# A change to a kernel

A Trainium2 kernel in raw Bass. Each change is traced through the code before it is run; then its result is given, and at the end why.

## The inputs

From the reference program:

~~~python
D_MODEL = 1024
BATCH = 1
SEQ = 256
DEPTH = 2
GRID_W = 64
ROPE_THETA = 10000.0
Q_BLOCK = 128
EPS = 1e-6
GQA_HEADS = 8
GQA_KV_HEADS = 2
GQA_GROUP = GQA_HEADS // GQA_KV_HEADS
GQA_HEAD_DIM = D_MODEL // 16
GQA_Q_W = GQA_HEADS * GQA_HEAD_DIM
GQA_KV_W = GQA_KV_HEADS * GQA_HEAD_DIM
MLA_HEADS = 8
MLA_NOPE_DIM = D_MODEL // 16
MLA_ROPE_DIM = D_MODEL // 32
MLA_V_DIM = D_MODEL // 16
MLA_QK_DIM = MLA_NOPE_DIM + MLA_ROPE_DIM
MLA_Q_RANK = (3 * D_MODEL) // 8
MLA_KV_RANK = D_MODEL // 4
MLA_OUT_W = MLA_HEADS * MLA_V_DIM
D_FF = 4 * D_MODEL
SPLIT_SIZES = (GQA_Q_W, GQA_KV_W, GQA_KV_W, MLA_Q_RANK, MLA_KV_RANK, MLA_ROPE_DIM, 2 * D_MODEL)
IN_W = sum(SPLIT_SIZES)
SPLIT_POINTS = [int(v) for v in np.cumsum(SPLIT_SIZES)[:-1]]
CHUNK = 64
RET_HEADS = 4
RET_DK = 64
RET_DV = 64
RET_THETA = 10000.0
DIFF_HEADS = 4
DIFF_DK = 64
DIFF_DV = 2 * DIFF_DK
ROPE_THETA_2 = 500000.0
ROPE_DIMS = DIFF_DK // 4
GLA_HEADS = 4
GLA_DK = 32
GLA_DV = 64
GLA_RANK = 16
N_GROUPS = 8
def setup_inputs(seed=0):
    out = dict(first_inputs(seed))
    for name, value in second_inputs(seed + 1).items():
        if name != "x":
            out[name + "_2"] = value
    return out
def setup_inputs(seed=0):
    import zlib
    import numpy as np
    out = dict(_drawn_inputs(seed))
    spreads = {}
    factors = {'b_mod_2': 2.992,
     'norm1_g_2': 8.0,
     'norm2_g_2': 5.113,
     'ret_norm_g_2': 8.0,
     'diff_q_g_2': 8.0,
     'diff_k_g_2': 8.0,
     'lam_q1_2': 8.0,
     'lam_k1_2': 8.0,
     'lam_q2_2': 8.0,
     'lam_k2_2': 8.0,
     'diff_sub_g_2': 8.0,
     'gla_w_a2_2': 3.653,
     'gla_b_a_2': 8.0,
     'gla_norm_g_2': 8.0,
     'router_b_2': 3.259}
    for name, (base, spread) in spreads.items():
        noise = np.random.default_rng([zlib.crc32(name.encode()), seed]).standard_normal(out[name].shape)
        drawn = base * np.exp(spread * noise) if base else spread * noise
        out[name] = jnp.asarray(drawn.astype(out[name].dtype))
    for name, factor in factors.items():
        out[name] = (out[name] * factor).astype(out[name].dtype)
    return out
~~~

## The kernel

This version passes the check below. Parts that the changes do not touch are left out, as marked.

~~~python
import math
from contextlib import ExitStack
import numpy as np
import concourse.bass as bass
from concourse import mybir
F32 = mybir.dt.float32
I32 = mybir.dt.int32
U32 = mybir.dt.uint32
ALU = mybir.AluOpType
ACT = mybir.ActivationFunctionType
AX = mybir.AxisListType
DEPTH = 2
# ... lines 13 to 46 left out
class Queue:
    def __init__(self, sem, eng):
        self.sem, self.eng, self.n, self.seen = sem, eng, 0, {}
    def wait(self, *waits):
        for sem, v in flat(waits):
            if self.seen.get(id(sem), 0) < v:
                self.eng.wait_ge(sem, v)
                self.seen[id(sem)] = v
    def do(self, fn, *waits):
        if self.eng is not None:
            self.wait(*waits)
            fn(self.eng).then_inc(self.sem, 1)
        self.n += 1
        return (self.sem, self.n)
    def seq(self, fn, *waits):
        return self.do(fn, self.last(), *waits)
    def last(self):
        return (self.sem, self.n) if self.n else None
# ... lines 65 to 82 left out
def build(nc, d, out):
    with ExitStack() as ctx:
        def sb(name, n, dt=F32):
            return ctx.enter_context(nc.sbuf_tensor("t_" + name, [128, n], dt))
        def sem(name):
            return ctx.enter_context(nc.semaphore(name))
        ring = sb("ring", NSLOT * SLOT)
        X = sb("x", 2048)
# ... lines 91 to 94 left out
        growA = sb("growa", 1024)
        growB = sb("growb", 1024)
# ... lines 97 to 103 left out
        iota = sb("iota", 128)
        tri = sb("tri", 128)
        pow2 = sb("pow2", 32)
# ... lines 107 to 113 left out
        small = sb("small", 512)
        posi = sb("posi", 2, I32)
        idx8 = sb("idx8", 16, U32)
        flags = sb("flags", 34, I32)
        AR = sb("arena", ARENA)
        PS = ctx.enter_context(nc.psum_tensor("ps", [128, 8, 512], F32))
        sems = [sem(n) for n in ("s_vec", "s_act", "s_pe", "s_pool")]
        osems = [sem(n) for n in ("s_vec_more", "s_act_more", "s_pe_more")]
        s_const, s_const2 = sem("s_const"), sem("s_const2")
# ... lines 123 to 128 stand in the diff
            more = [VO, AO, TO]
            regs = [eng.alloc_register(f"{me}_flag{i}") for i in range(3)] if me in "VAT" else None
            def dma(dst, src, s, value, *waits):
                if S.eng is not None:
                    S.wait(*waits)
                    S.eng.dma_start(dst, src).then_inc(s, 16)
                return (s, value)
            def fv(t, off, *dims):
                n = int(np.prod(dims))
                ap = t[:, off:off + n]
                if len(dims) == 2:
                    ap = ap.rearrange("p (a b) -> p a b", a=dims[0])
                elif len(dims) == 3:
                    ap = ap.rearrange("p (a b c) -> p a b c", a=dims[0], b=dims[1])
                elif len(dims) == 4:
                    ap = ap.rearrange("p (a b c e) -> p a b c e", a=dims[0], b=dims[1], c=dims[2])
                return ap
# ... lines 146 to 156 stand in the diff
                for dst, src in ((ropeA, "k_ropea"), (ropeB, "k_ropeb"), (r1, "v_r1"), (ones, "k_ones"),
                                 (iota, "k_iota"), (tri, "k_tri"), (pow2, "k_pow2"), (rb, "v_rb"),
                                 (dmask, "k_dmask"), (gmask, "k_gmask"), (rmask, "k_rmask"), (trig, "k_freq"),
                                 (posi, "v_pos")):
                    n += 16
                    dma(dst[:, :], d[src], s_const2, n)
                n += 16
                return dma(fv(rw, 0, 8, 32), d["router_w_2"].rearrange("(k p) n -> p k n", p=128), s_const2, n)
# ... lines 165 to 168 left out
            def load(pieces):
# ... lines 170 to 172 left out
                for src, o, dims, stride in pieces:
# ... lines 174 to 177 left out
                    tok = dma(dst, src, s_slot[i], counts[i], s.free)
# ... lines 179 to 200 left out
            def mm(e, o, l, r, first, last, **kw):
                return e.matmul(o, l, r, start=first, stop=last, **kw)
            def group(bank, cols, pairs, *waits, parts=slice(0, 128)):
                def fn(e):
                    n = len(pairs)
                    for i, (l, r) in enumerate(pairs):
                        ins = mm(e, bank.ap[parts, cols[0]:cols[1]], l, r, i == 0, i == n - 1)
# ... lines 208 to 229 left out
            def rstd(ss, n, off, inv, *waits):
                o = small[:, off:off + n]
                t = V.seq(lambda e: e.tensor_scalar(o, ss, inv, EPS, ALU.mult, ALU.add), *waits)
                return G.seq(lambda e: e.tensor_tensor(o, o, half[:, 0:n], ALU.pow), t, CONST)
            def everyone():
                return [q.last() for q in (V, A, T, G)]
            banks, upper = Banks(list(range(8))), Banks([4, 5, 6, 7])
            def norm_to_T(gain, shift, xtiles, *waits, mid=None):
                x3, xn3 = fv(X, 0, 2, 1024), fv(XN, 0, 2, 1024)
                done, xtoks = [], {}
                for t in range(2):
# ... lines 241 to 250 stand in the diff
                                                       ALU.pow), v, CONST)
                    v = V.do(lambda e: e.tensor_scalar(xn3[:, t, :], x3[:, t, :], small[:, o + 3:o + 4], None,
                                                       ALU.mult), g, a, V.last())
                    if t and mid:
                        mid(done)
                    for j in range(2):
# ... lines 257 to 262 left out
                        if shift is None or j == 0:
                            tok = V.do(lambda e: e.tensor_tensor(
                                dst, b4, bc(gain[:, 4 * j:4 * j + 4].unsqueeze(2), [128, 4, 128]), ALU.mult),
                                p, waits)
                            b.free = [tok]
                            if shift is not None:
                                tok = V.seq(lambda e: e.tensor_tensor(
                                    dst, dst, bc(shift[:, 4 * j:4 * j + 4].unsqueeze(2), [128, 4, 128]), ALU.add))
# ... lines 271 to 281 left out
            def silu_factor(dst, src, n, *waits):
                a = A.seq(lambda e: e.activation(dst, src, ACT.Exp, scale=-1.0), *waits)
                V.seq(lambda e: e.tensor_scalar(dst, dst, 1.0, None, ALU.add), a)
                return V.seq(lambda e: e.reciprocal(dst, dst))
            cact = small[:, 400:408]
            c_col = cv[:, CV["c"]:CV["c"] + 8]
            silu_factor(small[:, 408:416], c_col, 8, CONST)
            V.seq(lambda e: e.tensor_tensor(cact, c_col, small[:, 408:416], ALU.mult))
# ... lines 290 to 310 left out
            def residual(bk, row, normed, ready, *waits):
                x3 = fv(X, 0, 2, 1024)
                def tile(t):
                    o = 16 + 8 * t
                    r = None
                    if normed:
                        for h in range(2):
                            a = A.do(lambda e: e.activation(fv(XN, 512 * (2 * t + h), 512), bk[2 * t + h].ap,
                                                            ACT.Square, scale=1.0 / 32,
                                                            accum_out=small[:, o + h:o + h + 1]), ready[t], waits)
                        v = V.seq(lambda e: e.tensor_scalar(small[:, o + 2:o + 3], small[:, o:o + 1],
                                                            small[:, o + 1:o + 2], EPS, ALU.add, ALU.add), a)
                        r = G.seq(lambda e: e.tensor_tensor(small[:, o + 3:o + 4], small[:, o + 2:o + 3],
                                                            half[:, 0:1], ALU.pow), v)
                    for h in range(2):
                        b = bk[2 * t + h]
                        tmp = fv(XN, 512 * (2 * t + h), 512)
                        if normed:
                            v = V.do(lambda e: e.scalar_tensor_tensor(
                                tmp, b.ap, small[:, o + 3:o + 4], row[:, h * 512:h * 512 + 512], ALU.mult, ALU.mult),
# ... lines 331 to 338 left out
            def first_part(dst, w, c0, n, ready, phase):
                s, wt, tok = load_cols(w, c0, n)
                b = upper.take()
                p = group(b, (0, n), [(ut[:, k, 0:128], wt[:, k, :]) for k in range(8)], tok, ready)
                x = evac(dst[:, 0, c0:c0 + n], b.ap[:, 0:n], p, phase, eng=A)
                b.free = [x]
                part[c0] = (s, wt, tok, x)
            def project(dst, w, cols, ready, phase=(), between={}):
                toks = []
                for c0, n in cols:
# ... lines 349 to 362 left out
            def read_flags(*waits):
                if regs:
                    q = [q for q in (V, A, T) if q.eng is not None][0]
                    q.wait(*waits)
                    for i in range(2):
                        eng.reg_load(regs[i], flags[0:1, i:i + 1])
            def when_more(e_, r, body):
                before = [q.last() for q in more]
# ... lines 371 to 378 left out
                if r == 1:
                    eng.reg_alu(regs[2], regs[e_ // 16], 1 << (e_ % 16), ALU.bitwise_and)
                    guard = eng.If_cmp(regs[2], 0, "IS_GT")
                else:
                    eng.reg_load(regs[2], flags[0:1, 2 + e_:3 + e_])
# ... lines 384 to 387 left out
                if own[0].n > n0[i]:
                    with eng.Else():
                        own[0].wait(before[i])
                        eng.sem_inc(own[0].sem, own[0].n - n0[i])
                own[0].seen, main[0].seen = seen
            def small_load(dst, src, *waits):
                i = misc[0] % 12
                misc[0] += 1
                return dma(dst, src, s_misc[i], 16 * ((misc[0] + 11) // 12), *waits)
            def rowb(t, off, n, shape):
                ap = t[:, off:off + n]
                for _ in range(len(shape) - 2):
                    ap = ap.unsqueeze(1)
                return bc(ap, shape)
            def angles(*waits):
                pf = small[:, 124:126]
# ... lines 404 to 408 left out
                V.seq(lambda e: e.tensor_tensor(ang, bc(pf.unsqueeze(2), [128, 2, 40]), fv(trig, 0, 2, 40), ALU.mult))
# ... lines 410 to 420 left out
                V.seq(lambda e: e.tensor_scalar(R4[:, 1, :, :], ang, math.pi / 2, None, ALU.add))
                rint(N4, R4, inv, MAGIC)
                for part in (TWO_PI_HI, TWO_PI_LO):
                    V.seq(lambda e, part=part: e.scalar_tensor_tensor(
# ... lines 425 to 431 stand in the diff
                ph = everyone()
                z = fv(AR, 0, 2, 1440)
                R = norm_to_T(cv[:, CV["pre_mix", l]:CV["pre_mix", l] + 8], None, xtiles, CONST, ph_ut,
                              mid=lambda r: first_part(z, d["w_in"][l], 0, 512, r, ph))
                ph = everyone()
# ... lines 437 to 446 left out
                Zt = project(z, d["w_in"][l], [(0, 512), (512, 512), (1024, 416)], R, ph)
                if l == 0:
                    CONST2 = load_constants()
                negb = small[:, 32:48]
                bg = CV["b_gate", l]
                vnb = V.seq(lambda e: e.tensor_scalar(negb, cv[:, bg:bg + 16], -1.0, None, ALU.mult), ph)
                gexp = []
                for c in range(4):
                    s, wt, tok = load_cols(d["w_in"][l], 1440 + 512 * c, 512)
                    for j in range(2):
# ... lines 457 to 461 left out
                        for jj in range(2):
                            m = 4 * c + 2 * j + jj
                            a = A.do(lambda e, b=b, jj=jj, m=m: e.activation(
                                gT[:, m, :], b.ap[:, 256 * jj:256 * jj + 256], ACT.Exp, scale=-1.0,
                                bias=negb[:, m:m + 1]), p, ph, vnb)
# ... lines 467 to 474 left out
                st = fv(small, 64, 2, 12)
                V.seq(lambda e: e.tensor_reduce(st[:, :, 0:10], t1.rearrange("p t (h d) -> p t h d", d=64), AX.X, ALU.add))
# ... lines 477 to 485 left out
                g = G.seq(lambda e: e.tensor_tensor(small[:, 64:88], small[:, 64:88], half[:, 0:24], ALU.pow), v)
                z4 = z[:, :, 0:640].rearrange("p t (h d) -> p t h d", d=64)
                V.seq(lambda e: e.tensor_tensor(z4, z4, bc(st[:, :, 0:10].unsqueeze(3), [128, 2, 10, 64]), ALU.mult), g)
# ... lines 489 to 493 left out
                V.seq(lambda e: e.tensor_tensor(t14, z4, bc(cosA.unsqueeze(2), [128, 2, 10, 64]), ALU.mult))
                for t in range(2):
# ... lines 496 to 498 left out
                    for f in range(2):
                        V.seq(lambda e, z5=z5, o5=o5, s5=s5, f=f: e.tensor_tensor(
                            o5[:, :, :, f, :], z5[:, :, :, 1 - f, :],
                            bc(s5[:, :, f, :].unsqueeze(1), [128, 10, 2, 16]), ALU.mult))
                vq = V.seq(lambda e: e.tensor_tensor(z[:, :, 0:640], t1, t2, ALU.add))
                for kv in range(2):
                    vk = V.seq(lambda e, kv=kv: e.tensor_copy(
                        kd[:, :, kv, :, :], bc(z[:, :, 512 + 64 * kv:576 + 64 * kv].unsqueeze(2), [128, 2, 2, 64])))
                def gate_share(m, n):
                    V.seq(lambda e: e.tensor_scalar(gT[:, m:m + n, :], gT[:, m:m + n, :], 1.0, None, ALU.add),
                          gexp[m // 4])
                    V.seq(lambda e: e.reciprocal(gT[:, m:m + n, :], gT[:, m:m + n, :]))
# ... lines 511 to 516 left out
                def rope_b(x4, tmp, nh, *waits, ts=(0, 1)):
# ... lines 518 to 520 left out
                    V.seq(lambda e: e.tensor_tensor(ta[:, sl], x4[:, sl], bc(cosB[:, sl, :].unsqueeze(2),
                                                                             [128, len(ts), nh, 32]), ALU.mult), *waits)
                    for t in ts:
                        for b2 in range(2):
                            for f in range(2):
                                o, i = 16 * b2 + 8 * f, 16 * b2 + 8 * (1 - f)
                                V.seq(lambda e, t=t, o=o, i=i: e.tensor_tensor(
                                    tb[:, t, :, o:o + 8], x4[:, t, :, i:i + 8],
                                    bc(sinB[:, t, o:o + 8].unsqueeze(1), [128, nh, 8]), ALU.mult))
                    return V.seq(lambda e: e.tensor_tensor(x4[:, sl], ta[:, sl], tb[:, sl], ALU.add))
                vkr = rope_b(z[:, :, 1408:1440].unsqueeze(2), SC, 1)
                V.seq(lambda e: e.tensor_copy(kc[:, 0, :, 64:96], bc(z[:, 0, 1408:1440].unsqueeze(1), [128, 8, 32])))
                vkc = V.seq(lambda e: e.tensor_copy(kc[:, 1, :, 64:96], bc(z[:, 1, 1408:1440].unsqueeze(1), [128, 8, 32])))
# ... lines 534 to 599 left out
                def attn_a(h, mla, turned_):
# ... lines 601 to 614 left out
                    P = P2.take()
                    for t in range(2):
                        a = A.do(lambda e, t=t: e.activation(P.ap[:, t, :], s3[:, t, :], ACT.Exp, scale=scale,
                                                             bias=small[:, o + 2 + t:o + 3 + t],
                                                             accum_out=small[:, o + 4 + t:o + 5 + t]), v, P.free, start)
# ... lines 620 to 675 left out
                gr = small_load(growA[:, :], bc(d["post_mix_g"][l:l + 1, :], [128, 1024]), ph)
# ... lines 677 to 686 left out
                xtiles = residual(bk, growA, True, ready, gr)
                if stop == ("mix", l):
                    break
                ph = everyone()
# ... lines 691 to 699 left out
                R = norm_to_T(cv[:, CV["pre_ffn", l]:CV["pre_ffn", l] + 8], None, xtiles, T.last(), mid=first_up)
                ph = everyone()
# ... lines 702 to 739 left out
                for c in range(8):
# ... lines 741 to 749 left out
                    if c == 4:
                        gr = small_load(growA[:, :], bc(d["post_ffn_g"][l:l + 1, :], [128, 1024]), start)
# ... lines 752 to 757 left out
                xtiles, ph_ut = residual(bk, growA, True, ready, gr), T.last()
# ... lines 759 to 761 left out
            for l in range(DEPTH):
                if stop and stop[0] in ("mix", "ffn"):
                    break
                ph = everyone()
                lam_init = 0.8 - 0.6 * math.exp(-0.3 * l)
                mc = 48 * l
                Ac = small[:, 128:144]
                V.seq(lambda e: e.scalar_tensor_tensor(Ac[:, 0:8], modc[:, mc + 8:mc + 16], 1.0,
                                                       cv[:, CV["norm1", l]:CV["norm1", l] + 8], ALU.add, ALU.mult), ph)
                v = V.seq(lambda e: e.scalar_tensor_tensor(Ac[:, 8:16], modc[:, mc + 32:mc + 40], 1.0,
                                                           cv[:, CV["norm2", l]:CV["norm2", l] + 8], ALU.add, ALU.mult))
                rr2 = small_load(r2[:, :], d["v_r2"][l], ph)
# ... lines 774 to 780 stand in the diff
                S1 = SA + 4608
                gq, gk = fv(AR, SA, 256), fv(AR, SA + 256, 256)
                E8, Q8 = fv(AR, SA + 512, 8, 256), fv(AR, SA + 2560, 8, 256)
                lam = small[:, 144:152]
                neglam = lam[:, 5:6]
                dd = z2[:, :, 1024:2048]
                d4 = dd.rearrange("p t (h d) -> p t h d", d=64)
                rr, rT = fv(XN, 0, 2, 512), fv(XN, 1024, 4, 256)
                got = {}
                def gate_diag(c0, tmp):
                    dg = fv(AR, tmp, 8, 128)
                    return V.seq(lambda e: e.tensor_tensor(dg, bc(ident[:, :].unsqueeze(1), [128, 8, 128]),
                                                        bc(modc[:, c0:c0 + 8].unsqueeze(2), [128, 8, 128]), ALU.mult),
                              ph)
                def gate_row(dst, tmp, v):
                    for n in range(2):
                        b = banks.take()
                        p = group(b, (0, 512), [(ones[:, 0:128], fv(AR, tmp + 512 * n, 512))], v)
                        b.free = [evac(dst[:, 512 * n:512 * n + 512], b.ap, p, ph, eng=A)]
                    return p
                def rotate(xa, xb, oa, ob, tmps, cos, sin, shape, *waits):
                    for o, x, c in ((tmps[0], xa, cos), (tmps[1], xb, sin), (tmps[2], xa, sin), (tmps[3], xb, cos)):
                        V.seq(lambda e, o=o, x=x, c=c: e.tensor_tensor(o, x, bc(c.unsqueeze(2), shape), ALU.mult), *waits)
                    V.seq(lambda e: e.tensor_tensor(oa, tmps[0], tmps[1], ALU.subtract))
                    return V.seq(lambda e: e.tensor_tensor(ob, tmps[2], tmps[3], ALU.add))
                def silu_gate(g, tmp, x):
                    silu_factor(tmp, g, 0, x, V.last())
                    return V.seq(lambda e: e.tensor_tensor(g, g, tmp, ALU.mult))
                def gla_prep(x):
# ... lines 810 to 812 left out
                    p = turn([(b.ap[:, w * 256 + t * 128:w * 256 + t * 128 + 128],
                               z2[:, t, 2560 + 128 * w:2688 + 128 * w], 128) for w in range(2) for t in range(2)],
                             b.free, x)
                    evac(gq, b.ap[:, 0:256], p, ph, eng=A, scale=32 ** -0.5)
                    b.free = [evac(gk, b.ap[:, 256:512], p, ph, eng=A)]
                    b = banks.take()
                    p = turn([(b.ap[0:16, t * 128:t * 128 + 128], z2[:, t, 3072:3088], 128) for t in range(2)], b.free)
                    x = evac(gaT, b.ap[0:16, 0:256], p, ph, eng=A)
# ... lines 821 to 824 left out
                    v = V.seq(lambda e: e.tensor_scalar(la, b.ap[:, 0:256], cv[:, gb:gb + 1], None, ALU.add), p, ph)
# ... lines 826 to 833 left out
                    for i, w in enumerate((64, 32, 16, 8, 4, 2, 1, 128)):
                        g3 = GG.rearrange("p (n w) -> p n w", w=2 * w)
                        o3 = E8[:, i, :].rearrange("p (n w) -> p n w", w=2 * w)
                        V.seq(lambda e, g3=g3, o3=o3, w=w: e.tensor_tensor(
                            o3, g3, bc(g3[:, :, w - 1:w], [128, 128 // w, 2 * w]), ALU.subtract))
# ... lines 839 to 841 left out
                    V.seq(lambda e: e.tensor_tensor(Q8, E8, bc(gq.unsqueeze(1), [128, 8, 256]), ALU.mult), a)
                    V.seq(lambda e: e.tensor_tensor(E8, E8, bc(gk.unsqueeze(1), [128, 8, 256]), ALU.mult))
                    got["gla"] = silu_gate(z2[:, :, 3088:3344], fv(AR, S1, 2, 256), x)
                def ret_rotate(x):
                    x5 = z2[:, :, 0:512].rearrange("p t (h f q) -> p t h f q", f=2, q=32)
                    o5 = rr.rearrange("p t (h f q) -> p t h f q", f=2, q=32)
# ... lines 848 to 857 stand in the diff
                        p = turn([(b.ap[:, i * 256 + t * 128:i * 256 + t * 128 + 128],
                                   rr[:, t, (2 * j + i) * 128:(2 * j + i) * 128 + 128], 128)
# ... lines 860 to 865 stand in the diff
                            xl, r2[:, R2[a_]:R2[a_] + 64], r2[:, R2[b_]:R2[b_] + 64], 1.0, 0.0, ALU.mult, ALU.add,
                            lam[:, i:i + 1]), rr2)
                    a = A.seq(lambda e: e.activation(lam[:, 2:4], lam[:, 0:2], ACT.Exp), v)
                    V.seq(lambda e: e.tensor_tensor(lam[:, 4:5], lam[:, 3:4], lam[:, 2:3], ALU.subtract), a)
                    V.seq(lambda e: e.tensor_scalar(neglam, lam[:, 4:5], -lam_init, None, ALU.add))
# ... lines 871 to 878 stand in the diff
                    v = V.seq(lambda e: e.tensor_reduce(ss.rearrange("p (t h) -> p t h", t=2),
                                                        sq.rearrange("p t (h d) -> p t h d", d=64), AX.X, ALU.add))
                    g = rstd(ss, 32, 280, 1.0 / 64, v)
                    r3 = small[:, 280:312].rearrange("p (t h) -> p t h", t=2)
                    V.seq(lambda e: e.tensor_tensor(d4, d4, bc(r3.unsqueeze(3), [128, 2, 16, 64]), ALU.mult), g)
                    for i, nm in enumerate(("dq", "dk")):
                        V.seq(lambda e, i=i, nm=nm: e.tensor_tensor(
                            d4[:, :, 8 * i:8 * i + 8, :], d4[:, :, 8 * i:8 * i + 8, :],
                            rowb(r2, R2[nm], 64, [128, 2, 8, 64]), ALU.mult))
# ... lines 888 to 897 stand in the diff
                    ss = small[:, 160:160 + 2 * H]
                    v = V.seq(lambda e: e.tensor_reduce(ss.rearrange("p (t h) -> p t h", t=2),
                                                        tmp.rearrange("p t (h d) -> p t h d", d=D), AX.X, ALU.add))
                    return rstd(ss, 2 * H, 200, 1.0 / D, v)
                def head_norm(off, H, D, gain, tmp, gate, x):
# ... lines 903 to 905 left out
                    r3 = small[:, 200:200 + 2 * H].rearrange("p (t h) -> p t h", t=2)
                    V.seq(lambda e: e.tensor_tensor(s4, s4, bc(r3.unsqueeze(3), [128, 2, H, D]), ALU.mult), g)
# ... lines 908 to 912 left out
                PA = Turn([fv(AR, S1 + 384 * i, 384) for i in range(3)])
                PB = Turn([fv(AR, S1 + 1152 + 384 * i, 384) for i in range(2)])
                aT2 = Turn([fv(AR, S1 + 1920 + 384 * i, 384) for i in range(2)])
                sc6 = Turn([fv(AR, S1 + 512 * i, 512) for i in range(6)])
                W4 = [fv(AR, MX + o, 384) for o in (256, 640, 1280, 1664)]
# ... lines 918 to 920 left out
                def ret_scores():
                    ws = []
                    for h in range(4):
# ... lines 924 to 930 left out
                        p = T.do(fn, b.free, got["rT"])
                        v = V.do(lambda e: e.tensor_tensor(W4[h], b.ap[:, 0:384], rmask[:, 384 * h:384 * h + 384],
                                                           ALU.mult), p, got["rowA"], got["rowB"])
# ... lines 934 to 936 left out
                def ret_out(ws):
                    for h, v in enumerate(ws):
                        w = W4[h]
                        vv = [z2[:, t, 512 + 64 * h:576 + 64 * h] for t in range(2)]
# ... lines 941 to 948 left out
                def diff_t(h):
                    b = bQ.take()
                    p = turn([(b.ap[:, w * 256 + t * 128:w * 256 + t * 128 + 128],
                               dd[:, t, 512 * w + 128 * h:512 * w + 128 * h + 128], 128)
                              for w in range(2) for t in range(2)], b.free, got["diff"])
# ... lines 954 to 957 left out
                def diff_a(h, qk, x):
                    ps = (PA.take(), PB.take())
                    o = 320 + 16 * (h % 2)
                    for c in range(2):
# ... lines 962 to 968 left out
                        for t, (c0, c1) in enumerate(low):
                            v = V.do(lambda e: e.tensor_tensor_reduce(
                                ps[c].ap[:, c0:c1], b.ap[:, c0:c1], dmask[:, c0:c1], 1.0, -3.0e38, ALU.add, ALU.max,
                                small[:, o + 2 * c + t:o + 2 * c + t + 1]), p, ps[c].free, V.last())
                        b.free = [v]
                    qk.free = [p]
                    v = V.seq(lambda e: e.tensor_scalar(small[:, o + 4:o + 8], small[:, o:o + 4], -0.125, None, ALU.mult))
                    for c in range(2):
                        for t, (c0, c1) in enumerate(low):
                            i = 2 * c + t
                            a = A.do(lambda e: e.activation(
                                ps[c].ap[:, c0:c1], ps[c].ap[:, c0:c1], ACT.Exp, scale=0.125,
                                bias=small[:, o + 4 + i:o + 5 + i], accum_out=small[:, o + 8 + i:o + 9 + i]), v)
                    return ps, a, o
                def diff_n(ps, a, o):
                    V.seq(lambda e: e.reciprocal(small[:, o + 12:o + 16], small[:, o + 8:o + 12]), a)
                    V.seq(lambda e: e.tensor_scalar(small[:, o + 14:o + 16], small[:, o + 14:o + 16], neglam, None,
                                                    ALU.mult))
                    for t, (c0, c1) in enumerate(low):
                        V.seq(lambda e: e.tensor_scalar(
                            ps[0].ap[:, c0:c1], ps[0].ap[:, c0:c1], small[:, o + 12 + t:o + 13 + t], None, ALU.mult))
                        v = V.seq(lambda e: e.scalar_tensor_tensor(
                            ps[0].ap[:, c0:c1], ps[1].ap[:, c0:c1], small[:, o + 14 + t:o + 15 + t], ps[0].ap[:, c0:c1],
# ... lines 992 to 1003 left out
                def diff_b(h, at, x):
                    vv = [z2[:, t, 2048 + 128 * h:2176 + 128 * h] for t in range(2)]
# ... lines 1006 to 1071 left out
                def gla_out(t, lv, pair, res, first):
                    cross = len(lv) == 1
                    def fn(e):
                        for i in range(len(lv)):
                            for j in range(2):
                                h = 2 * pair + j
                                last = cross or (t == 0 and lv[i] == 7)
                                ins = mm(e, og.ap[:, 256 * t + 64 * h:256 * t + 64 * h + 64],
                                         res[j][0].ap[:, 128 * i:128 * i + 128],
                                         z2[:, 0 if cross else t, 2816 + 64 * h:2880 + 64 * h],
                                         first and i == 0 and j == 0, last, skip_group_check=True)
# ... lines 1083 to 1092 left out
                for i, it in enumerate(items):
# ... lines 1094 to 1098 left out
                    if i == 2:
                        r3 = small[:, 200:208].rearrange("p (t h) -> p t h", t=2)
                        V.seq(lambda e: e.tensor_tensor(ds4, ds4, bc(r3.unsqueeze(3), [128, 2, 4, 128]), ALU.mult), g)
# ... lines 1102 to 1115 left out
                vgo = head_norm(768, 4, 64, R2["gla"], fv(XN, 1024, 2, 256), z2[:, :, 3088:3344], x)
# ... lines 1117 to 1134 left out
                xtiles = residual(bk, growA, False, ready)
                if stop == ("b2mix", l):
                    break
                ph = everyone()
                R = norm_to_T(Ac[:, 8:16], modc[:, mc + 24:mc + 32], xtiles, T.last())
                start = everyone()
                acc = fv(AR, 0, 2, 1024)
                gates = fv(AR, 2048, 2, 32)
                sc = fv(AR, 2112, 2, 32)
                bi = fv(AR, 2176, 2, 32)
                t0, t1_ = fv(AR, 2240, 2, 32), fv(AR, 2304, 2, 32)
                p8, m8, w8 = fv(AR, 2368, 6, 2, 8), fv(AR, 2464, 2, 8), fv(AR, 2480, 2, 8)
                xf = fv(AR, 2496, 16)
                ws_ = fv(AR, 2512, 16)
# ... lines 1149 to 1152 left out
                silu_factor(sc, b.ap[:, 0:64].rearrange("p (t e) -> p t e", t=2), 0, p, start)
                b.free = [V.last()]
# ... lines 1155 to 1161 left out
                V.seq(lambda e: e.tensor_tensor(bi, sc, bc(rb[:, :].unsqueeze(1), [128, 2, 32]), ALU.add))
                b4 = bi.rearrange("p t (g e) -> p t g e", e=4)
                for i, (x_, y_) in enumerate(((0, 1), (2, 3), (0, 2), (1, 3), (0, 3), (1, 2))):
# ... lines 1165 to 1169 left out
                for t in range(2):
                    V.seq(lambda e, t=t: e.max(m8[:, t, :], p8[:, 0, t, :]))
                    V.seq(lambda e, t=t: e.max_index(idx8[:, 8 * t:8 * t + 8], m8[:, t, :], p8[:, 0, t, :]))
                    V.seq(lambda e, t=t: e.tensor_copy(xf[:, t:t + 1], idx8[:, 8 * t:8 * t + 1]))
                    V.seq(lambda e, t=t: e.tensor_scalar(xf[:, t:t + 1], xf[:, t:t + 1], 4.0, None, ALU.mult))
                    V.seq(lambda e, t=t: e.tensor_scalar(t0[:, t, :], iota[:, 0:32], xf[:, t:t + 1], 0.0, ALU.subtract,
                                                         ALU.is_ge))
                    V.seq(lambda e, t=t: e.tensor_scalar(t1_[:, t, :], iota[:, 0:32], xf[:, t:t + 1], 3.0, ALU.subtract,
                                                         ALU.is_le))
                V.seq(lambda e: e.tensor_tensor(t0, t0, t1_, ALU.mult))
                V.seq(lambda e: e.tensor_tensor(bi, bi, t0, ALU.mult))
# ... lines 1181 to 1203 stand in the diff
                    mm(e, b.ap[:, 32:64], ones[:, 0:128], sel[:, 0, :], True, False)
                    mm(e, b.ap[:, 32:64], tri[:, :], sel[:, 1, :], False, True)
# ... lines 1206 to 1226 stand in the diff
                turns[0], turns[1] = 0, NSLOT + 1
                SG = Turn([fv(AR, M0, 2, 2, 64)])
                SS = Turn([fv(AR, M0 + 256 + 256 * i, 2, 128) for i in range(2)])
                XG = Turn([fv(AR, M0 + 768 + 1024 * i, 8, 2, 64) for i in range(2)])
# ... lines 1231 to 1243 left out
                def pick(e_, r, t, sg, ss):
                    return (lambda e: e.tensor_scalar(sg[:, t, :], iota[:, 0:64], rk4[:, r, t, e_:e_ + 1], None,
                                                      ALU.is_equal),
                            lambda e: e.tensor_scalar(ss[:, t, :], iota[:, :], rk4[:, r, t, e_:e_ + 1],
                                                      gates[:, t, e_:e_ + 1], ALU.is_equal, ALU.mult))
# ... lines 1249 to 1280 left out
                def scatter(st_, y, first, last):
                    def fn(e):
                        for t, n in ((0, 0), (1, 1), (1, 0), (0, 1)):
                            ins = mm(e, held[2 * t + n].ap, st_[64 * n:64 * n + 64, 128 * t:128 * t + 128],
                                     y[64 * n:64 * n + 64, :], first, last, skip_group_check=True)
# ... lines 1286 to 1289 left out
                def s_pick(e_):
                    sg, ss = SG.take(), (SS.take(), SS.take())
                    vs = []
                    for i in range(2):
                        for t in range(2):
                            f1, f2 = pick(e_ + i, 0, t, sg.ap[:, :, i, :], ss[i].ap)
                            V.do(f1, sg.free, start)
                            v = V.do(f2, ss[i].free, start)
                        vs.append(v)
                    xg = XG.take()
                    return sg, ss, vs, xg, xg.free
# ... lines 1301 to 1324 left out
                def silu_mul(VQ, AQ, ex, h, *waits):
                    a = AQ.do(lambda e: e.activation(ex, bH.ap[:, 0:256], ACT.Exp, scale=-1.0), *waits)
                    VQ.seq(lambda e: e.tensor_scalar(ex, ex, 1.0, None, ALU.add), a)
                    VQ.seq(lambda e: e.reciprocal(ex, ex))
                    VQ.seq(lambda e: e.tensor_tensor(ex, ex, bH.ap[:, 0:256], ALU.mult))
                    return VQ.seq(lambda e: e.tensor_tensor(h, ex, bH.ap[:, 256:512], ALU.mult))
                def others():
                    return [q.last() for q in more]
                picks, xs_, sts, hid = {0: s_pick(0)}, {}, {}, {}
# ... lines 1334 to 1339 stand in the diff
                    p = T.do(turned(bT.ap, lambda i: h.ap[:, 128 * i:128 * i + 128]), bT.free, hv)
                    h.free = [p]
                    ht = HT.take()
                    x = A.do(copied(ht.ap, bT.ap[:, 0:256]), p, ht.free, start)
                    bT.free = [x]
                    j, i = (e_ + 1) // 2 + 1, (e_ + 1) % 2
                    if j in picks:
                        xs_[j] = s_gather(picks[j], i)
# ... lines 1348 to 1352 left out
                    if j in picks:
                        sts[2 * j + i] = s_turn_st(picks[j], i)
                    ps = T.do(scatter(st_.ap, y.ap, first, last), yx, stx, hstart)
                    y.free, st_.free = [ps], [ps]
                    sd.free = [p]
                    def more_down(r):
# ... lines 1359 to 1362 left out
                        if r < 3:
                            when_more(e_, r + 1, more_down)
                    when_more(e_, 1, more_down)
                    for x_ in (sd, bY, y):
                        x_.free = x_.free + others()
                for e_ in range(32):
                    sw, wg, tg = load_two(d["w_gate_2"][l, e_], d["w_up_2"][l, e_], 0)
                    su, wu, tu = load_two(d["w_gate_2"][l, e_], d["w_up_2"][l, e_], 512)
                    if e_ > 0 and e_ % 2 == 0 and e_ + 2 < 32:
                        picks[e_ // 2 + 1] = s_pick(e_ + 2)
                    (xg, xx), st_ = xs_[e_ // 2], sts.pop(e_)
                    xa = xg.ap[:, :, e_ % 2, :]
                    T.do(product(xa, wg, 0), tg, bH.free, xx)
# ... lines 1376 to 1387 stand in the diff
                        finish(e_ - 1, e_ == 1, False)
                    def more_up(r):
                        now = [everyone(), others()]
                        for t in range(2):
                            f1, f2 = pick(e_, r, t, oSG, oSS)
# ... lines 1393 to 1403 left out
                        if r < 3:
                            when_more(e_, r + 1, more_up)
                    when_more(e_, 1, more_up)
# ... lines 1407 to 1409 left out
                xtiles = residual(held, growB, False, [T.last()] * 2, others(), everyone())
# ... lines 1411 to 1413 left out
            fin = [f() for f in xtiles]
            dma(out[0].rearrange("(t p) n -> p t n", p=128), fv(X, 0, 2, 1024), s_out, 16, fin)
# ... lines 1416 to 1433 left out
def constants():
    f = np.float32
    P = np.arange(128)
# ... lines 1437 to 1460 left out
    for i, w in enumerate((64, 32, 16, 8, 4, 2, 1)):
# ... lines 1462 to 1483 left out
def layouts(a):
    o = {}
    col = lambda v: np.ascontiguousarray(v.reshape(-1, 128).T)
    cols = []
    for key in ("pre_mix_g", "q_a_norm_g", "kv_a_norm_g", "b_gate", "pre_ffn_g", "norm1_g_2", "norm2_g_2",
                "gla_b_a_2", "b_mod_2"):
        for l in range(DEPTH):
            cols.append(col(a[key][l]))
    cols.append(col(a["c_2"][0]))
    o["v_cols"] = np.concatenate(cols, 1)
# ... lines 1494 to 1518 left out
~~~

## The check

Each version is built for the chip and then run in the instruction-level simulator with its race detector on. The run must end, and the outputs must be finite and agree with the reference within bounds. A version can fail by a data race, a semaphore race, a deadlock, NaN or inf, wrong values, a read of memory that it has not written, or a refusal by the build. The simulator fills memory that was never written with NaN and refuses most reads of bytes that still belong to an earlier tile.

## Change 1, to the kernel above

~~~diff
--- before.py
+++ after.py
@@ -123,6 +123,7 @@
         s_slot = [sem(f"s_slot{i}") for i in range(NSLOT + 1)]
         s_misc = [sem(f"s_misc{i}") for i in range(12)]
         s_out = sem("s_out")
+        s_x = [sem("s_x0"), sem("s_x1")]
         def walk(me, eng):
             V, A, T, G, S = (Queue(s, eng if n == me else None) for n, s in zip("VATGS", sems + [None]))
             VO, AO, TO = (Queue(s, eng if n == me else None) for n, s in zip("VAT", osems))
@@ -146,11 +147,10 @@
             def bc(ap, shape):
                 return ap.to_broadcast(shape)
             nconst = 0
+            XLOAD = [dma(fv(X, 1024 * t, 1024), d["x"][0, 128 * t:128 * t + 128, :], s_x[t], 16) for t in range(2)]
             for dst, src in ((half, "k_half"), (ident, "k_ident"), (cv, "v_cols")):
                 nconst += 16
                 dma(dst[:, :], d[src], s_const, nconst)
-            nconst += 16
-            dma(fv(X, 0, 2, 1024), d["x"][0].rearrange("(t p) n -> p t n", p=128), s_const, nconst)
             CONST = (s_const, nconst)
             def load_constants():
                 n = 0
@@ -241,10 +241,10 @@
                     o = 4 * t
                     xtoks[t] = xtiles[t]()
                     a = A.do(lambda e: e.activation(xn3[:, t, 0:512], x3[:, t, 0:512], ACT.Square, scale=1.0 / 32,
-                                                    accum_out=small[:, o:o + 1]), xtoks[t], waits)
+                                                    accum_out=small[:, o:o + 1]), xtoks[t])
                     v = V.do(lambda e: e.tensor_tensor_reduce(xn3[:, t, 512:1024], x3[:, t, 512:1024],
                                                               x3[:, t, 512:1024], 1.0 / 1024, 0.0, ALU.mult, ALU.add,
-                                                              small[:, o + 1:o + 2]), xtoks[t], waits)
+                                                              small[:, o + 1:o + 2]), xtoks[t])
                     v = V.seq(lambda e: e.tensor_scalar(small[:, o + 2:o + 3], small[:, o:o + 1], small[:, o + 1:o + 2],
                                                         EPS, ALU.add, ALU.add), a)
                     g = G.do(lambda e: e.tensor_tensor(small[:, o + 3:o + 4], small[:, o + 2:o + 3], half[:, 0:1],
@@ -425,7 +425,7 @@
                         fv(XN, 320, 160), fv(XN, 480, 160), -part, fv(XN, 320, 160), ALU.mult, ALU.add))
                 v = V.seq(lambda e: e.tensor_scalar(R4, R4, 3.1415925, -3.1415925, ALU.min, ALU.max))
                 A.seq(lambda e: e.activation(trig[:, :], fv(XN, 320, 160), ACT.Sin), v)
-            xtiles, ph_ut = [lambda: CONST, lambda: CONST], None
+            xtiles, ph_ut = [lambda: XLOAD[0], lambda: XLOAD[1]], None
             stop = d.get("stop")
             mod_done = [0]
             for l in range(DEPTH):
@@ -774,7 +774,7 @@
                 wa = small_load(wa2[0:16, :], d["gla_w_a2_2"][l], ph)
                 z2 = fv(AR, 0, 2, 3344)
                 R = norm_to_T(Ac[:, 0:8], modc[:, mc:mc + 8], xtiles, ph, v,
-                              mid=lambda r: first_part(z2, d["w_in_2"][l], 2560, 512, r, ph))
+                              mid=lambda r: first_part(z2, d["w_in_2"][l], 1024, 512, r, ph))
                 ph = everyone()
                 MX, SA = 6688, 8736
                 mixed = fv(AR, MX, 2, 1024)
@@ -848,10 +848,9 @@
                     got["rr"] = rotate(x5[:, :, :, 0, :], x5[:, :, :, 1, :], o5[:, :, :, 0, :], o5[:, :, :, 1, :],
                                        [fv(AR, S1 + 512 * i, 2, 8, 32) for i in range(4)],
                                        cos3[:, :, 0:32], sin3[:, :, 0:32], [128, 2, 8, 32], x, xn_free)
-                def ret_gate(x):
-                    silu_gate(z2[:, :, 768:1024], fv(AR, S1, 2, 256), x)
-                    gate_diag(mc + 16, MX)
-                    got["dg"] = gate_diag(mc + 40, MX + 1024)
+                def gate_rows(x):
+                    got["rowA"] = gate_row(growA, MX, got["dg"])
+                    got["rowB"] = gate_row(growB, MX + 1024, got["dg"])
                 def ret_turn(x):
                     for j in range(2):
                         b = banks.take()
@@ -860,6 +859,9 @@
                                   for i in range(2) for t in range(2)], b.free, got["rr"])
                         got["rT"] = evac(fv(XN, 1024 + 512 * j, 512), b.ap, p, xn_free, eng=A)
                         b.free = [got["rT"]]
+                    silu_gate(z2[:, :, 768:1024], fv(AR, S1, 2, 256), x)
+                    gate_diag(mc + 16, MX)
+                    got["dg"] = gate_diag(mc + 40, MX + 1024)
                     xl = fv(AR, S1, 64)
                     for i, (a_, b_) in enumerate((("lq1", "lk1"), ("lq2", "lk2"))):
                         v = V.seq(lambda e, i=i, a_=a_, b_=b_: e.tensor_tensor_reduce(
@@ -871,8 +873,6 @@
                     V.seq(lambda e: e.tensor_scalar(r2[:, R2["sub"]:R2["sub"] + 128], r2[:, R2["sub"]:R2["sub"] + 128],
                                                     1.0 - lam_init, None, ALU.mult))
                 def diff_prep(x):
-                    got["rowA"] = gate_row(growA, MX, got["dg"])
-                    got["rowB"] = gate_row(growB, MX + 1024, got["dg"])
                     sq = fv(AR, S1, 2, 1024)
                     V.seq(lambda e: e.tensor_tensor(sq, dd, dd, ALU.mult), x)
                     ss = small[:, 240:272]
@@ -888,10 +888,10 @@
                     got["diff"] = rotate(d4[:, :, :, 0:8], d4[:, :, :, 8:16], d4[:, :, :, 0:8], d4[:, :, :, 8:16],
                                          [fv(AR, S1 + 256 * i, 2, 16, 8) for i in range(4)],
                                          cos3[:, :, 32:40], sin3[:, :, 32:40], [128, 2, 16, 8])
-                cols = [(2560, 512), (3072, 272), (0, 512), (512, 512), (1024, 512), (1536, 512), (2048, 512)]
+                cols = [(1024, 512), (1536, 512), (2560, 512), (3072, 272), (0, 512), (512, 512), (2048, 512)]
                 xn_free = T.last()
                 zt = project(z2, d["w_in_2"][l], cols, R, ph,
-                             {3072: gla_prep, 0: ret_rotate, 512: ret_gate, 1024: ret_turn, 1536: diff_prep})
+                             {1536: diff_prep, 3072: gla_prep, 0: ret_rotate, 512: ret_turn, 2048: gate_rows})
                 def norm_squares(off, H, D, tmp, x):
                     src = mixed[:, :, off:off + H * D]
                     V.seq(lambda e: e.tensor_tensor(tmp, src, src, ALU.mult), x)
@@ -1181,23 +1181,17 @@
                 V.seq(lambda e: e.tensor_scalar(t0, t0, 3.0e38, -3.0e38, ALU.mult, ALU.add))
                 V.seq(lambda e: e.tensor_tensor(bi, bi, t0, ALU.add))
                 for t in range(2):
-                    V.seq(lambda e, t=t: e.max(m8[:, t, :], bi[:, t, :]))
+                    V.do(lambda e, t=t: e.max(m8[:, t, :], bi[:, t, :]), V.last() if t == 0 else None)
+                for t in range(2):
                     V.seq(lambda e, t=t: e.max_index(idx8[:, 8 * t:8 * t + 8], m8[:, t, :], bi[:, t, :]))
-                    V.seq(lambda e, t=t: e.tensor_copy(xf[:, 2 * t:2 * t + 2], idx8[:, 8 * t:8 * t + 2]))
-                    for i, o in enumerate((t0, t1_)):
-                        V.seq(lambda e, t=t, i=i, o=o: e.tensor_scalar(o[:, t, :], iota[:, 0:32],
-                                                                       xf[:, 2 * t + i:2 * t + i + 1], None, ALU.is_equal))
-                        V.seq(lambda e, t=t, i=i, o=o: e.tensor_tensor_reduce(
-                            o[:, t, :], o[:, t, :], sc[:, t, :], 1.0, 0.0, ALU.mult, ALU.add,
-                            ws_[:, 2 * t + i:2 * t + i + 1]))
-                w22 = ws_[:, 0:4].rearrange("p (t i) -> p t i", t=2)
-                V.seq(lambda e: e.tensor_reduce(ws_[:, 4:6], w22, AX.X, ALU.add))
-                V.seq(lambda e: e.reciprocal(ws_[:, 6:8], ws_[:, 4:6]))
-                V.seq(lambda e: e.tensor_tensor(gates, t0, t1_, ALU.add))
-                V.seq(lambda e: e.tensor_tensor(gates, gates, bc(ws_[:, 6:8].unsqueeze(2), [128, 2, 32]), ALU.mult))
+                V.seq(lambda e: e.tensor_copy(xf[:, 0:16], idx8[:, 0:16]))
                 sel, rk4, cnt = fv(AR, 2528, 2, 32), fv(AR, 2592, 4, 2, 32), fv(AR, 2848, 32)
                 fl = fv(AR, 2880, 34)
-                v = V.seq(lambda e: e.tensor_scalar(sel, gates, 0.0, None, ALU.is_gt))
+                x8 = xf.rearrange("p (t n) -> p t n", t=2)
+                for i, o in enumerate((t0, t1_)):
+                    V.do(lambda e: e.tensor_tensor(o, bc(iota[:, 0:32].unsqueeze(1), [128, 2, 32]),
+                                                   bc(x8[:, :, i:i + 1], [128, 2, 32]), ALU.is_equal), V.last())
+                v = V.seq(lambda e: e.tensor_tensor(sel, t0, t1_, ALU.add))
                 b = banks.take()
                 def fn(e):
                     mm(e, b.ap[:, 0:32], tri[:, :], sel[:, 0, :], True, True)
@@ -1206,21 +1200,16 @@
                     mm(e, b.ap[:, 64:96], ones[:, 0:128], sel[:, 0, :], True, False)
                     return mm(e, b.ap[:, 64:96], ones[:, 0:128], sel[:, 1, :], False, True)
                 p = T.do(fn, b.free, v)
-                V.seq(lambda e: e.tensor_copy(cnt, b.ap[:, 64:96]), p)
+                V.do(lambda e: e.tensor_tensor(gates, sel, sc, ALU.mult))
+                V.seq(lambda e: e.tensor_reduce(ws_[:, 4:6], gates, AX.X, ALU.add))
+                V.seq(lambda e: e.reciprocal(ws_[:, 6:8], ws_[:, 4:6]))
+                V.seq(lambda e: e.tensor_tensor(gates, gates, bc(ws_[:, 6:8].unsqueeze(2), [128, 2, 32]), ALU.mult))
                 V.seq(lambda e: e.tensor_scalar(rk4[:, 0, :, :], b.ap[:, 0:64].rearrange("p (t e) -> p t e", t=2),
                                                 1.0, None, ALU.add))
+                V.do(lambda e: e.tensor_copy(cnt, b.ap[:, 64:96]))
                 b.free = [V.last()]
                 V.seq(lambda e: e.tensor_tensor(rk4[:, 0, :, :], rk4[:, 0, :, :], sel, ALU.mult))
                 V.seq(lambda e: e.tensor_scalar(rk4[:, 0, :, :], rk4[:, 0, :, :], -1.0, None, ALU.add))
-                for r in range(1, 4):
-                    V.seq(lambda e: e.tensor_scalar(rk4[:, r, :, :], rk4[:, 0, :, :], -64.0 * r, None, ALU.add))
-                V.seq(lambda e: e.tensor_scalar(fl[:, 2:34], cnt, 64.0, None, ALU.is_gt))
-                V.seq(lambda e: e.tensor_tensor(fl[:, 2:34], fl[:, 2:34], pow2[:, :], ALU.mult))
-                V.seq(lambda e: e.tensor_reduce(fl[:, 0:2], fl[:, 2:34].rearrange("p (a b) -> p a b", a=2), AX.X,
-                                                ALU.add))
-                V.seq(lambda e: e.tensor_copy(fl[:, 2:34], cnt))
-                v = V.seq(lambda e: e.tensor_copy(flags[:, :], fl))
-                read_flags(v)
                 start = everyone()
                 M0 = 3072
                 slots[NSLOT].free = everyone()
@@ -1334,6 +1323,15 @@
                 s_gather(picks[0], 0)
                 xs_[0] = s_gather(picks[0], 1)
                 sts[0], sts[1] = s_turn_st(picks[0], 0), s_turn_st(picks[0], 1)
+                for r in range(1, 4):
+                    V.seq(lambda e: e.tensor_scalar(rk4[:, r, :, :], rk4[:, 0, :, :], -64.0 * r, None, ALU.add))
+                V.seq(lambda e: e.tensor_scalar(fl[:, 2:34], cnt, 64.0, None, ALU.is_gt))
+                V.seq(lambda e: e.tensor_tensor(fl[:, 2:34], fl[:, 2:34], pow2[:, :], ALU.mult))
+                V.seq(lambda e: e.tensor_reduce(fl[:, 0:2], fl[:, 2:34].rearrange("p (a b) -> p a b", a=2), AX.X,
+                                                ALU.add))
+                V.seq(lambda e: e.tensor_copy(fl[:, 2:34], cnt))
+                v = V.seq(lambda e: e.tensor_copy(flags[:, :], fl))
+                read_flags(v)
                 def finish(e_, first, last):
                     (h, hv), (st_, stx) = hid.pop(e_)
                     sd, wd, td = load_rows(d["w_down_2"][l, e_], 0, 4)
@@ -1376,12 +1374,13 @@
                     p = T.do(product(xa, wu, 1), tu)
                     if e_ % 2:
                         xg.free = [p]
+                    if e_ == 0:
+                        picks[1] = s_pick(2)
                     ex, h = EX.take(), HH.take()
                     v = silu_mul(V, A, ex.ap, h.ap, p, ex.free, h.free, start)
                     bH.free, ex.free = [v], [v]
                     hid[e_] = ((h, v), st_)
                     if e_ == 0:
-                        picks[1] = s_pick(2)
                         xs_[1] = s_gather(picks[1], 0)
                         sts[2] = s_turn_st(picks[1], 0)
                     else:
~~~

### Trace

1. The diff, hunk by hunk.
 - New `s_x` semaphores; the X load becomes two DMAs before the constants; `CONST` loses one DMA.
 - `norm_to_T`: `waits` is dropped from the Square and from the `tensor_tensor_reduce`, which write XN and `small`.
 - `xtiles` now yields `XLOAD[t]`.
 - `first_part` takes columns 1024 instead of 2560.
 - `ret_gate` folds into `ret_turn`; the gate rows (growA, growB, from MX) move to `gate_rows`; `diff_prep` loses them.
 - `cols` and the hooks are reordered.
 - Router: top-2 batched over both tiles; `gates`, `cnt`, `rk4` reordered around the PE count matmuls in bank `b`.
 - The flags block moves after the first gathers.
 - `s_pick(2)` moves ahead of `silu_mul`.

2. X load. `fv(X, 1024 * t, 1024)` is [128,1024], as is the source slice. Each tile has its own semaphore, reaching 16 once. `CONST` becomes 48 for three DMAs. Each reader waits `xtoks[t]`, which is `XLOAD[t]`. This closes.

3. Does dropping `waits` in `norm_to_T` lose the ident or gain loads? The pow op `G.do(..., v, CONST)` still waits CONST, the XN scaling waits `g`, and its token comes after it. The gain multiply still has `p, waits`. In later norms XN was last written by `residual` in the same tile's columns, and `xtoks[t]` is that tile's token. In the first norm no access to XN precedes the XN write in the printed lines. Lines 290 to 310 are left out; nothing printed contradicts this.

4. Column order. `part[1024]` is loaded first and (1024, 512) is first in `cols`, so the slot order matches. Coverage is still all seven pieces: 1024, 1536, 2560, 3072, 0, 512, 2048. `diff_prep` at 1536 has columns 1024 to 2048; `gla_prep` at 3072 has 2560 to 3344; `ret_turn` at 512 has 768 to 1024. The column data closes.

5. What else does each hook read, now that the order differs? Old V order: gla_prep, ret_rotate, ret_gate, ret_turn, diff_prep. New: diff_prep, gla_prep, ret_rotate, ret_turn, gate_rows. `diff_prep` reads `rowb(r2, R2[nm], 64, [128, 2, 8, 64])`. The writer of r2 is `rr2 = small_load(r2[:, :], d["v_r2"][l], ph)`, a DMA on an `s_misc` semaphore.
 Who waits on `rr2`? The printed use is in `ret_turn`: the lambda `tensor_tensor_reduce(...), rr2)`. Before the change V passed that wait at hook 1024, ahead of `diff_prep` at 1536. Now `ret_turn` runs at 512, the sixth piece, and `diff_prep` after the second.

6. Could another wait cover it? The chain in `diff_prep` is: the square waits `x`; the reduce waits V; `rstd` waits v and CONST; the scaling waits `g`; the dq and dk multiplies are plain `V.seq`. `norm_to_T` was passed `ph, v`, with v the Ac op; neither is rr2. `x` depends on the weight slot's DMA, issued later than r2's on the same engine. The Trainium skill's DMA page says completion is not FIFO per issuing engine and one DMA's completion says nothing of another's. So the r2 read in `diff_prep` is likely unordered with the DMA write, for both layers. That would be a data race found by ordering, even though r2 has probably landed by then in simulated time.

7. Scratch under the new order. `sq` at S1..S1+2048 is written after `x`, and A waited `ph` before its evacuation, so the earlier phase is ordered. The later S1 uses in gla, rotate and silu are chained by `V.seq` and `V.last()`. `gate_diag` writes MX..MX+2048; `gate_rows` waits `got["dg"]`, the later of two V ops. `ret_scores` waits rowA and rowB before W4 overwrites MX. These close.

8. Router top-2. For t=0 the max waits `V.last()`, so bi is complete; t=1 writes a different m8 half and reads the same bi. `max_index` and the copy of 16 indices are `V.seq`. `xf` holds 16, viewed as [128,2,8]; columns i=0 and 1 broadcast to [128,2,32]. The lambdas run at once, so `i` and `o` bind correctly. `sel = t0 + t1_` is 0 or 1. The values match the old form: the gate weight is sc at the chosen experts divided by their sum.

9. The PE counts. `p = T.do(fn, b.free, v)` writes bank columns 0 to 96. Before, `V.seq(lambda e: e.tensor_copy(cnt, b.ap[:, 64:96]), p)` carried the only wait on `p`. Now the following V lines are
 `V.do(lambda e: e.tensor_tensor(gates, sel, sc, ALU.mult))` with no wait;
 three `V.seq` on gates and ws_, waiting V only;
 `V.seq(... rk4[:, 0, :, :], b.ap[:, 0:64] ...)`, V only;
 `V.do(... tensor_copy(cnt, b.ap[:, 64:96]))`, none.
 Nothing makes V wait for T, so VectorE reads a PSUM bank that TensorE may still be writing. The Trainium skill's PSUM page calls a TensorE write against a VectorE read of one bank and quadrant a collision. This is a second unordered pair.

10. The gates product also reads `sel`, written by the V op directly before it, with no wait on it. The Trainium skill's VectorE page says the drain does not make a same-engine read-after-write safe. This is a third unordered pair.

11. Flags block. `fl` is columns 2880 to 2914, below M0 = 3072, and survives the gathers. `read_flags(v)` precedes the expert loop and the first `when_more`. The extra `rk4` rounds are read in `more_up`, which collects `everyone()`. This closes.

12. `s_pick(2)` at e_=0: SG has one buffer, whose readers in `s_gather(picks[0], 0)` and `(…, 1)` are issued earlier. The release line is left out. Moving the pick ahead of `silu_mul` adds no new operand.

13. Ranking. The earliest is step 6: in layer 0 of the second block, the dq multiply reads r2 with no wait on its DMA. The PSUM read without `p` comes later in the same layer, with the `sel` read just before it. All, if they hold, are missing orderings of data accesses, so the forecast is that the race detector reports a data race.

Verdict before the run: it fails with a data race (chance of passing: 3 in 100).

### Result

The version failed with a data race.

~~~text
RaceCondition: Single-core race (core 0)
READ(t_arena) without proper synchronization with prior op WRITE(t_arena) which is DVE instruction #900, but this READ is only synchronized with DVE instructions through #899.
Prior Instruction I-2829 : DVE TensorTensor wait:S[s_vec]>=861 out=[dt.float32@t_arena_set+2528:[[17200, 128], [1, 64]]] in=[dt.float32@t_arena_set+2240:[[17200, 128], [1, 64]], dt.float32@t_arena_set+2304:[[17200, 128], [1, 64]]] op=AluOpType.add  update:S[s_vec]++1
Current Instruction I-2830 : DVE TensorTensor out=[dt.float32@t_arena_set+2048:[[17200, 128], [1, 64]]] in=[dt.float32@t_arena_set+2528:[[17200, 128], [1, 64]], dt.float32@t_arena_set+2112:[[17200, 128], [1, 64]]] op=AluOpType.mult  update:S[s_vec]++1
~~~

## Trying a fix

Step 10 found this: DVE #900, I-2829, is the add into `sel` at arena 2528; I-2830, the `gates` product, reads it with DVE ordered only through #899. Steps 9 and 6 name the companion slips, `p` and `rr2`, which are mended too.

~~~diff
--- before.py
+++ after.py
@@ -885,5 +885,5 @@
                         V.seq(lambda e, i=i, nm=nm: e.tensor_tensor(
                             d4[:, :, 8 * i:8 * i + 8, :], d4[:, :, 8 * i:8 * i + 8, :],
-                            rowb(r2, R2[nm], 64, [128, 2, 8, 64]), ALU.mult))
+                            rowb(r2, R2[nm], 64, [128, 2, 8, 64]), ALU.mult), rr2)
                     got["diff"] = rotate(d4[:, :, :, 0:8], d4[:, :, :, 8:16], d4[:, :, :, 0:8], d4[:, :, :, 8:16],
                                          [fv(AR, S1 + 256 * i, 2, 16, 8) for i in range(4)],
@@ -1201,10 +1201,10 @@
                     return mm(e, b.ap[:, 64:96], ones[:, 0:128], sel[:, 1, :], False, True)
                 p = T.do(fn, b.free, v)
-                V.do(lambda e: e.tensor_tensor(gates, sel, sc, ALU.mult))
+                V.seq(lambda e: e.tensor_tensor(gates, sel, sc, ALU.mult))
                 V.seq(lambda e: e.tensor_reduce(ws_[:, 4:6], gates, AX.X, ALU.add))
                 V.seq(lambda e: e.reciprocal(ws_[:, 6:8], ws_[:, 4:6]))
                 V.seq(lambda e: e.tensor_tensor(gates, gates, bc(ws_[:, 6:8].unsqueeze(2), [128, 2, 32]), ALU.mult))
                 V.seq(lambda e: e.tensor_scalar(rk4[:, 0, :, :], b.ap[:, 0:64].rearrange("p (t e) -> p t e", t=2),
-                                                1.0, None, ALU.add))
+                                                1.0, None, ALU.add), p)
                 V.do(lambda e: e.tensor_copy(cnt, b.ap[:, 64:96]))
                 b.free = [V.last()]
~~~

`V.seq` makes the `gates` product wait for `sel`; `p` on the `rk4` op orders both bank reads after the counts while the gate arithmetic still precedes that wait; `rr2` orders the dq and dk reads. No count or buffer changes, and every awaited token is issued earlier, so no deadlock follows. The remaining risk is a second fault behind the first, in the moved flags block or `s_pick(2)`, which rest partly on left-out lines. Chance of passing: 82 in 100.

The patched version passed the check.

The run confirms that the three waits together pass the check; the patched version was not run on a chip. `V.seq` cures the reported pair, and `p` closes the bank reads that lacked a wait. The cause counts `rr2` among the "companion slips", but no run showed that one to be a fault; a left-out line may already order the read. VectorE gives up running the product past `sel`; the reordering stays.

## Why change 1 failed

In the code `do` waits only on the tokens passed to it, whereas `seq` adds `self.last()`. Before the change the `gates` ops were `V.seq`, and the copy of `cnt` carried `p` ahead of the other bank read.

The rule comes from the VectorE page of the Trainium skill: the drain does not make a same-engine read-after-write safe. A chip could therefore read stale `sel`, though this op pair was not measured there.

The trace in hindsight. The leading cause was not the one reported. Step 10 holds the reported pair, but step 13 ranked it behind r2: "The earliest is step 6".

Step 6's "unordered with the DMA write" did not forecast the message: the failing run reported `sel`. The patched version adds `rr2`, so its pass does not show whether the read needed it. Step 6's "one DMA's completion says nothing of another's" is too wide. The skill's DMA page says that completion is not FIFO per issuing engine, but also that a semaphore increment lands only after every earlier write from the same SDMA engine. Whether the awaited weight DMA uses all the engines of r2's DMA rests on left-out lines, so the chip doubt stays open.

Step 9's PSUM doubt is sound, and the patched version removes it with `p`; alone it was not run. Steps 3 and 12, and step 7's claim about A's wait, rest partly on left-out lines.

To carry over. When a change reorders ops and turns `seq` into `do`, or moves the op that carried another engine's token, check for each `do` whether its inputs include the output of an earlier op that no wait on its queue covers yet, and whether every read of another engine's output, such as a PSUM read of a matmul, still follows a wait on it.
